# A change to a kernel

A Trainium2 kernel in Tile. Each change is traced through the code before it is run; then its result is given, and at the end why.

## The inputs

From the reference program:

~~~python
D_MODEL = 1024
BATCH = 1
SEQ = 1024
DEPTH = 1
DEC_BATCH = 8
DEC_SEQ = 4
PAST_LEN = 256
PAGE_SIZE = 128
D_ATTN = D_MODEL // 2
D_SSM = D_MODEL - D_ATTN
QK_DIM = 64
V_DIM = 2 * QK_DIM
N_HEADS = D_ATTN // V_DIM
N_BUCKETS = 32
MAX_DISTANCE = 128
SSM_GROUP = 16
N_SSM_GROUPS = D_SSM // SSM_GROUP
SSM_STATE = 64
Q_BLOCK = 128
EPS = 1e-6
NEG_INF = -1e30
QK_W = N_HEADS * 2 * QK_DIM
SPLITS = (QK_W, 2 * QK_W, 2 * QK_W + N_HEADS * V_DIM,
          2 * QK_W + N_HEADS * V_DIM + D_ATTN,
          2 * QK_W + N_HEADS * V_DIM + D_ATTN + D_SSM)
D_IN_PROJ = 2 * QK_W + N_HEADS * V_DIM + D_ATTN + 2 * D_SSM
kernel_name = "hymba_diffattn_s5_step"
~~~

## The kernel

This version passes the check below. Parts that the changes do not touch are left out, as marked.

~~~python
import math
from contextlib import ExitStack
import numpy as np
import concourse.bass as bass
import concourse.tile as tile
from concourse import mybir
F32 = mybir.dt.float32
F32R = mybir.dt.float32r
I32 = mybir.dt.int32
AF = mybir.ActivationFunctionType
OP = mybir.AluOpType
AX = mybir.AxisListType
D = 1024
S = 1024
NB = 8
NQ = 4
NTOK = S + NB * NQ
NT = 8
KT = 8
NH = 4
QD = 64
W = 512
NPAGE = 2
EPS = 1e-6
LAM_INIT = 0.8 - 0.6 * math.exp(0.0)
BIG = 1e30
NBUCK = 32
NG = 32
GC = 16
NP = 16
CH = 8
NK = S // CH
SPLITS = ((0, 352), (352, 352), (704, 352))
UC = 145
HC = 137
VW = 383
UNITS = ("M0 T0 C20 D0 U0 L0 W N0 M1 P0 C30 X U1 L1 C21 C32 S0 N1 C31 C22 U2 L2 O0 M2 G G U3 S1 G N2 L3 G O1 "
         "M3 G P1 G S2 N3 Q0 G G S3 Z1 G A0 G O2 Z0 B0 Z2 O3 H0 Z3 H1 G H2 G Y0 H3 Y1 Y2 Y3").split()
GAP = 12
DUE = 5
LATS = 2
LATT = 0.9
LATO = 5
CAP = 25
LATK = 1
# ... lines 46 to 50 left out
LATL = 2
LATA = 8
LATB = 2
LATC = 2
LATD = 3
KB = 2
SJ = 2
NBUF = 8
NMORE = 2
LEAD = 4
PARTS = (256, 256, 512)
ORDER = ((0, 1, 2, 3, 4, 5, 6, 7, -1), (0, 1, 2, 3, 4, 5, -1, 6, 7))
PK = {}
SP = {}
CN = {}
def _offsets(table, items):
    o = 0
    for name, n in items:
        table[name] = (o, o + n)
        o += n
    return o
PK_W = _offsets(PK, [("norm_g", 8), ("b_glu", 4), ("ssm_d", 4), ("q_g", 1), ("k_g", 1), ("subln", 1)])
SP_W = _offsets(SP, [("a_re", 16), ("a_im", 16), ("ldt", 16), ("h_re", 128), ("h_im", 128)])
CN_W = _offsets(CN, [("id", 128), ("comb", 32), ("sum4", 32), ("same", 8), ("sel", 2), ("eye", 16)])
HOT_W = VW + 1
BP_W = _offsets({}, [("rel", 4), ("lam", 256)])
def _bucket(d):
    if d < NBUCK // 2:
        return d
    return min(NBUCK - 1, NBUCK // 2 + int(math.log(d / 16) / math.log(128 / 16) * 16))
# ... lines 81 to 100 left out
def _distances():
    c = np.zeros((33, HOT_W), np.float32)
    for i in range(VW):
        d = 255 - i
        c[NBUCK if d < 0 else _bucket(d), i] = 1.0
    return c
class Kernel:
    def __init__(self, nc, tc, ctx, I, O):
        self.nc, self.tc, self.ctx, self.I, self.O = nc, tc, ctx, I, O
    def pool(self, name, bufs=1, **kw):
        return self.ctx.enter_context(self.tc.tile_pool(name=name, bufs=bufs, **kw))
    def mm(self, out, lhsT, rhs, start, stop):
        self.nc.tensor.matmul(out, lhsT, rhs, start=start, stop=stop)
    def acc(self):
        return self.ps.tile([128, 512], F32, name="acc", tag="acc", bufs=3)
    def sc(self):
        return self.ps.tile([128, 512], F32, name="sc", tag="sc", bufs=2)
    def tr(self):
        return self.ps.tile([128, 512], F32, name="tr", tag="tr", bufs=2)
    def pv(self):
        return self.ps.tile([128, 512], F32, name="pv", tag="pv", bufs=1)
    def big(self, name):
        return self.p.tile([128, 8 * UC], F32, name=name, tag="big", bufs=4)
    def small(self, name, n=8):
        return self.sm.tile([128, n], F32, name=name, tag="small%d" % n, bufs=16 if n < 64 else 3)
    def rsqrt(self, out, x, tmp):
        v = self.nc.vector
        v.tensor_scalar(tmp.bitcast(I32), x.bitcast(I32), 1, None, op0=OP.logical_shift_right)
        v.tensor_scalar(out.bitcast(I32), tmp.bitcast(I32), -1, 0x5F3759DF, op0=OP.mult, op1=OP.add)
        for _ in range(3):
            v.scalar_tensor_tensor(tmp, out, -0.5, out, op0=OP.mult, op1=OP.mult)
            v.tensor_tensor(tmp, tmp, x, op=OP.mult)
            v.scalar_tensor_tensor(out, tmp, 1.5, out, op0=OP.add, op1=OP.mult)
    def load_w(self, src, nk, more=0):
        nc = self.nc
        w = []
        for kt in range(nk):
            raw = self.raws.tile([128, W], F32, name="wraw", tag="wraw", bufs=3)
            s = src(kt)
            nc.sync.dma_start(raw.rearrange("p (s c) -> p s c", s=s.shape[1]) if len(s.shape) == 3 else raw, s)
            w.append(self.split_w(raw, kt < more))
        return w
    def split_w(self, raw, more=False):
        nc = self.nc
        ws = (self.fp if more else self.wp).tile([128, 2, W], F32R, name="ws", tag="ws", bufs=NMORE if more else 9)
        hi, lo = ws[:, 0, :], ws[:, 1, :]
        nc.scalar.activation(hi, raw, AF.Copy)
        if self.turn is not True:
            self.turn = 1 if not self.turn else 0
        (nc.vector if self.turn else nc.gpsimd).tensor_tensor(lo, raw, hi.bitcast(F32), op=OP.subtract)
        return hi, lo
    def stream_b(self, c0, first=0):
        nc, src = self.nc, self.I["w_in"]
        for half in range(first, 2):
            for k2 in range(KT // 2):
                raw = self.raws.tile([128, W], F32, name="wraw", tag="wraw", bufs=3)
                c = c0 + 256 * half
                nc.sync.dma_start(raw.rearrange("p (k c) -> p k c", k=2),
                                  src[256 * k2:256 * k2 + 256, c:c + 256].rearrange("(k p) c -> p k c", k=2))
                yield self.split_w(raw)
    def w_in_head(self, h):
        w = self.I["w_in"]
        return lambda kt: w[128 * kt:128 * kt + 128, 0:2048].rearrange(
            "p (s c) -> p s c", s=4)[:, :, 128 * h:128 * h + 128]
    def run(self):
        nc, tc = self.nc, self.tc
        self.turn = True
        self.p = self.pool("persist")
        self.sm = self.pool("small")
        self.ps = self.pool("psum", space=bass.MemoryType.PSUM)
        self.dr = self.pool("dram", space=bass.MemoryType.DRAM)
        self.raws = self.pool("raws")
        self.wp = self.pool("wp")
        p = self.p
        self.pk = p.tile([128, PK_W], F32, name="pk")
        nc.sync.dma_start(self.pk, self.I["pk"])
        self.proj = ExitStack()
        self.ap = self.proj.enter_context(tc.tile_pool(name="xt", bufs=1))
        with tc.tile_pool(name="ssm", bufs=1, side="right") as self.ss:
            self.first_phase()
        self.att = self.ctx.enter_context(tc.tile_pool(name="att", bufs=1, side="right", reuse_waits="tile"))
# ... lines 182 to 189 left out
    def mix(self, *lanes, until=False):
        lanes = [[g, share, 0.0] for g, share in lanes]
        main = lanes[0]
        while main in lanes if until else lanes:
            for lane in sorted(lanes, key=lambda l: l[2]):
                x = next(lane[0], -1)
                if x == -1:
# ... lines 197 to 206 left out
    def wait(self, since, span):
        while self.clock < since + span:
            yield None
    def pkc(self, name, i=0):
        a = PK[name][0] + i
        return self.pk[:, a:a + 1]
    def load_x(self, g):
        nc = self.nc
        cols = 384 if g < 2 else 288
        xs = self.xt[3 * g:3 * g + 3]
        for kt in range(KT):
            q = (self.tr, self.sc)[kt % 2]()
            for i, (x, n) in enumerate(xs):
                nc.tensor.transpose(q[:, 128 * i:128 * i + n], x[:, 128 * kt:128 * kt + 128], self.idn[0:n, 0:n])
            a = self.A[kt][:, :, 384 * g:384 * g + cols]
            nc.scalar.activation(a[:, 0, :], q[:, 0:cols], AF.Copy, scale=self.pkc("norm_g", kt))
            nc.vector.scalar_tensor_tensor(a[:, 1, :], q[:, 0:cols], self.pkc("norm_g", kt), a[:, 0, :].bitcast(F32),
                                           op0=OP.mult, op1=OP.subtract)
    def squares(self, g):
        for t in range(3 * g, 3 * g + 3):
            x, n = self.xt[t]
            self.nc.scalar.activation(x, x, AF.Square, accum_out=self.xv[0:n, t:t + 1])
    def cnc(self, name):
        a, b = CN[name]
        return self.cn[:, a:b]
    def stats(self):
        nc = self.nc
        xv = self.xv
        self.xr, self.xe, self.xh, tmp = (self.p.tile([128, 9], F32, name=n) for n in ("xr", "xe", "xh", "xtmp"))
        nc.vector.tensor_scalar(xv, xv, 1.0 / D, EPS, op0=OP.mult, op1=OP.add)
        nc.vector.tensor_scalar(self.xe, xv, EPS, None, op0=OP.mult)
        self.rsqrt(self.xr, xv, tmp)
        nc.vector.tensor_scalar(self.xh, self.xr, 0.5, None, op0=OP.mult)
    def spread(self):
        nc = self.nc
        self.R = self.ss.tile([128, NTOK], F32, name="R")
        dgs = self.ss.tile([128, 12 * NK], F32, name="diag", tag="X", bufs=1)[:, 0:NTOK]
        for t0 in range(0, 9, 3):
            r = self.tr()
            dg = dgs[:, 128 * t0:128 * t0 + (384 if t0 < 6 else 288)]
            w = 0
            for t in range(t0, t0 + 3):
                n = 128 if t < 8 else 32
                nc.vector.tensor_scalar(dg[:, w:w + n], self.idn[:, 0:n], self.xr[:, t:t + 1], None, op0=OP.mult)
                w += n
            self.mm(r[:, 0:w], self.ones, dg[:, 0:w], True, True)
            nc.scalar.activation(self.R[:, 128 * t0:128 * t0 + w], r[:, 0:w], AF.Copy)
    def b_chunk(self, w, m, n, ps):
        n0, nn = SPLITS[n]
        for kt in range(KT):
            c = 256 * (kt % 2) + 128 * (m % 2)
            wh, wl = (x[:, c:c + 128] for x in w[4 * (m // 2) + kt // 2])
            xh, xl = self.A[kt][:, 0, n0:n0 + nn], self.A[kt][:, 1, n0:n0 + nn]
            self.mm(ps, wh, xh, kt == 0, False)
            self.mm(ps, wh, xl, False, False)
            self.mm(ps, wl, xh, False, kt == KT - 1)
    def first_phase(self):
        self.u_d, self.U, self.E, self.H, self.z_d, self.z, self.gz, self.glus = {}, {}, {}, {}, {}, {}, {}, []
        self.zero = self.ss.tile([128, UC - NK], F32, name="zero")
        self.nc.gpsimd.memset(self.zero, 0.0)
        self.cn = self.p.tile([128, CN_W], F32, name="cn")
        nc = self.nc
        nc.sync.dma_start(self.cn, self.I["cn"])
        self.idn = self.cn[:, 0:128]
        self.A = [self.ap.tile([128, 2, NTOK], F32R, name="xt%d" % kt) for kt in range(KT)]
        self.xs = self.ap.tile([128, KT, 2, 32], F32R, name="xs")
        self.ones = self.ss.tile([128, 352], F32, name="ones", tag="gs", bufs=2)[:, 0:128]
        nc.gpsimd.memset(self.ones, 1.0)
        self.xv = self.p.tile([128, 9], F32, name="xv")
        nc.gpsimd.memset(self.xv, 1.0)
        self.xt = []
        spare = {"U": (8 * UC, 2), "St": (8 * UC, 1), "H": (8 * HC, 1), "BT": (1024, 2), "MT": (1024, 2), "E_re": (8 * NK, 1), "E_im": (8 * NK, 1)}
        raw = []
        src = self.I["w_in"]
        for t, tag in enumerate(("E_re", "E_im", "MT", "U", "U", "St", "H", "BT", "MT")):
            n = 128 if t < 8 else 32
            x = self.ss.tile([128, spare[tag][0]], F32, name="xtok", tag=tag, bufs=spare[tag][1])[0:n, 0:D]
# ... lines 284 to 291 left out
            if t == 4:
                self.sp = self.ss.tile([128, SP_W], F32, name="sp")
# ... lines 294 to 299 left out
        for n in range(3):
# ... lines 301 to 306 left out
            self.squares(n)
        self.wu += list(w)
        self.gs_d = {}
        gs = None
        unit = {"T": lambda i: self.stats(), "M": self.ssm_maps, "N": self.ssm_kernel, "D": lambda i: self.spread(), "U": self.u_store, "L": self.load_u, "P": self.phases,
                "Z": self.load_z, "Q": lambda i: self.load_wglu(), "A": lambda i: self.lam(), "B": lambda i: self.bias(), "H": self.load_gz, "Y": self.glu, "S": self.ssm_states, "O": self.ssm_out}
        with tc.manual_schedule(engines={mybir.EngineType.PE}):
            for c in UNITS:
                if c[0] == "W":
                    self.turn = None
                    wg = list(self.stream_b(2560))
                elif c[0] == "X":
                    for kt in range(KT):
                        self.nc.gpsimd.tensor_copy(self.xs[:, kt, :, :], self.A[kt][:, :, S:NTOK].bitcast(F32))
                    gs = self.gate(wg)
                elif c[0] == "C":
# ... lines 323 to 329 left out
    def gate(self, w):
        nc = self.nc
        for m in range(4):
            d = self.dr.tile([128, NTOK], F32, name="gsd%d" % m)
            for n, (n0, nn) in enumerate(SPLITS):
# ... lines 335 to 337 left out
                gs = self.ss.tile([128, 352], F32, name="gs", tag="gs", bufs=2)[:, 0:nn]
# ... lines 339 to 363 left out
    def u_store(self, m):
        nc = self.nc
        uT = self.uT[m]
        rp = self.R[:, 0:S].rearrange("p (k j) -> p j k", j=CH)
        rs = self.R[:, S:NTOK].rearrange("p (b j) -> p j b", j=NQ)
        nc.vector.tensor_tensor(uT[:, :, 0:NK], uT[:, :, 0:NK], rp, op=OP.mult)
        nc.vector.tensor_tensor(uT[:, 0:4, NK + 1:NK + 9], uT[:, 0:4, NK + 1:NK + 9], rs, op=OP.mult)
        nc.vector.tensor_tensor(uT[:, 4:8, NK + 9:NK + 17], uT[:, 4:8, NK + 9:NK + 17], rs, op=OP.mult)
        d = self.dr.tile([CH * 128, UC], F32, name="ud%d" % m)
        nc.sync.dma_start(d.rearrange("(j p) k -> p j k", j=CH)[:, ::-1], uT)
        self.u_d[m] = d
    def load_u(self, m):
        u = self.ss.tile([128, 8, UC], F32, name="U", tag="U", bufs=2)
        self.nc.sync.dma_start(u, self.u_d[m].rearrange("(p g) k -> p g k", g=8))
        self.U[m] = u
    def load_z(self, m):
# ... lines 380 to 382 left out
        for tag in (("U", "G"), ("St", "X"), ("U", "G"), ("H", None))[m]:
            if tag:
                t = self.ss.tile([128, tags[tag][0]], F32R, name="z", tag=tag, bufs=tags[tag][1])
            else:
                t = self.p.tile([128, 8 * UC], F32R, name="z", tag="big", bufs=4)
# ... lines 388 to 392 left out
    def load_wglu(self):
        self.wgl = self.load_w(lambda kt: self.I["w_glu"][128 * kt:128 * kt + 128, :], 4)
        self.hb = self.p.tile([128, 4], F32, name="hb")
        a, b = PK["b_glu"]
        self.nc.vector.tensor_scalar(self.hb, self.pk[:, a:b], 0.5, None, op0=OP.mult)
        self.os_d = self.dr.tile([4 * 128, NTOK], F32, name="osd")
    def load_gz(self, mo):
        nc = self.nc
        gz = self.gz[mo] = self.big("gz")[:, 0:NTOK]
        nc.sync.dma_start(gz, self.gs_d[mo])
        z = self.big("z")[:, 0:NTOK]
        nc.vector.tensor_tensor(z, self.z[mo][0].bitcast(F32), self.z[mo][1].bitcast(F32), op=OP.add)
        nc.gpsimd.tensor_tensor(gz, gz, z, op=OP.mult)
# ... lines 406 to 410 left out
        accs = [self.acc()[:, 0:nn] for n0, nn in SPLITS]
# ... lines 412 to 428 left out
    def cmul(self, eng, o_re, o_im, a_re, a_im, b_re, b_im, t1, t2, eng2=None):
        eng2 = eng2 or eng
        eng.tensor_tensor(o_re, a_re, b_re, op=OP.mult)
        eng.tensor_tensor(t1, a_im, b_im, op=OP.mult)
        eng.tensor_tensor(o_re, o_re, t1, op=OP.subtract)
        eng2.tensor_tensor(o_im, a_re, b_im, op=OP.mult)
        eng2.tensor_tensor(t2, a_im, b_re, op=OP.mult)
        eng2.tensor_tensor(o_im, o_im, t2, op=OP.add)
    def ssm_tables(self):
        nc, ss = self.nc, self.ss
        v, g = nc.vector, nc.gpsimd
        def col(name):
            a, b = SP[name]
            return self.sp[:, a:b]
        def t16(name, n=1):
            return ss.tile([128, n, 16], F32, name=name)
# ... lines 445 to 449 left out
        tb = ss.tile([128, 2 * 4 * 9 * 16], F32, name="bt", tag="G", bufs=2)
# ... lines 451 to 488 left out
        for x in (A_re, A_im):
            y = ss.tile([128, 9, 32], F32, name="P%d" % len(self.P))
# ... lines 491 to 510 left out
        bb_re, bb_im = ss.tile([128, 16, 16], F32, name="bb_re"), ss.tile([128, 16, 16], F32, name="bb_im")
        u1 = tb[:, 0:256].rearrange("p (t c) -> p t c", t=16)
        u2 = tb[:, 256:512].rearrange("p (t c) -> p t c", t=16)
        def bc(x):
            return x.rearrange("p (t o) -> p t o", o=1).to_broadcast([128, 16, 16])
        B = ss.tile([128, 8, 128], F32, name="B", tag="MT", bufs=2).rearrange("p g f -> p (g f)")[:, 0:512]
# ... lines 517 to 522 left out
        self.fin = ss.tile([128, 32], F32, name="fin")
        self.fins = ss.tile([128, 2, 16, NB], F32, name="fins")
        a4r, a4i = (x[:, 4][:, :, None].to_broadcast([128, 16, NB]) for x in (A_re, A_im))
        h_re, h_im = (col(n).rearrange("p (t b) -> p t b", t=16) for n in ("h_re", "h_im"))
        ft = ss.tile([128, 256], F32, name="ft", tag="kb", bufs=KB)
        f1, f2 = (ft[:, o:o + 128].rearrange("p (t b) -> p t b", t=16) for o in (0, 128))
        self.cmul(g, self.fins[:, 0], self.fins[:, 1], h_re, h_im, a4r, a4i, f1, f2)
    def phases(self, hf):
        v, ss = self.nc.vector, self.ss
        hs = slice(8 * hf, 8 * hf + 8)
        E_re = ss.tile([128, 8, NK], F32, name="E_re", tag="E_re", bufs=1)
        E_im = ss.tile([128, 8, NK], F32, name="E_im", tag="E_im", bufs=1)
        v.tensor_copy(E_re[:, :, 0], self.ec[:, 3, hs])
        v.tensor_copy(E_im[:, :, 0], self.es[:, 3, hs])
        tb = ss.tile([128, 12 * NK], F32, name="et", tag="X", bufs=1)
# ... lines 538 to 544 left out
    def sp_cols(self, name, m):
        a, b = SP[name]
        return self.sp[:, a:b].rearrange("p (t c) -> p t c", t=16)[:, 4 * m:4 * m + 4, :]
    def ssm_maps(self, m):
        nc, ss = self.nc, self.ss
# ... lines 550 to 555 left out
        def four(x, n):
            return x[:, :, None, :].to_broadcast([128, 4, n, 16])
        def pw(x, lo, n):
            return x[:, lo:lo + n, ts].rearrange("p j t -> p t j")[:, :, :, None].to_broadcast([128, 4, n, 16])
# ... lines 560 to 563 left out
        G = ss.tile([128, 2, 4, 9, 16], F32, name="G", tag="G", bufs=2)
# ... lines 565 to 567 left out
        G = ss.tile([128, 8, 9, 16], F32, name="G", tag="G", bufs=2)
        C = ss.tile([128, 2, 8, 16], F32, name="C", tag="kb", bufs=KB)
# ... lines 570 to 578 left out
        bd = ss.tile([128, 8, 32], F32, name="bd", tag="kb", bufs=KB)
# ... lines 580 to 584 left out
    def ssm_kernel(self, m):
        nc, ss = self.nc, self.ss
        v, g = nc.vector, nc.gpsimd
        w, G, bd = self.maps[m]
        BT = ss.tile([128, 8, 2, 64], F32, name="BT", tag="BT", bufs=2)
# ... lines 590 to 598 left out
        kk = ss.tile([128, 16, 16], F32, name="kk", tag="kb", bufs=KB)
# ... lines 600 to 602 left out
        kd = self.dr.tile([128, 256], F32, name="kd%d" % m)
        nc.sync.dma_start(kd, kk.rearrange("p j c -> p (j c)"))
        MT = ss.tile([128, 8, 128], F32, name="MT", tag="MT", bufs=2)
# ... lines 606 to 609 left out
    def ssm_states(self, m):
        nc, ss = self.nc, self.ss
# ... lines 612 to 614 left out
        U = self.U[m]
        G, BT, MT = self.maps[m]
        St = ss.tile([128, 2, 4, UC], F32, name="St", tag="St", bufs=1)
# ... lines 618 to 625 left out
        e4 = slice(4 * (m % 2), 4 * (m % 2) + 4)
        er, ei = (x[:, e4, :] for x in self.E[m // 2])
        sr, si = St[:, 0, :, 0:NK], St[:, 1, :, 0:NK]
        X = ss.tile([128, 3, 4, NK], F32, name="X", tag="X", bufs=1)
# ... lines 630 to 640 left out
        H = ss.tile([128, 8, HC], F32, name="H", tag="H", bufs=1)
# ... lines 642 to 645 left out
        for g2, ps in enumerate(halves):
# ... lines 647 to 649 left out
        for g2, ps in enumerate(halves):
            g.tensor_tensor(H[64:128, g2::2, 1:NK + 1], X[ps, 1], x3[ps], op=OP.add)
        g.tensor_copy(self.fin[:, 8 * m:8 * m + 8], H[:, :, NK])
        for r, n in ((0, "h_re"), (1, "h_im")):
            for g2, ps in enumerate(halves):
                g.tensor_copy(H[halves[r], g2::2, NK + 1:HC], col(n)[ps])
        g.tensor_tensor(self.fins[:, :, ts, :], self.fins[:, :, ts, :], St[:, :, :, NK + 9:UC], op=OP.add)
        if m == 3:
# ... lines 658 to 660 left out
    def ssm_out(self, m):
        nc = self.nc
        U, H = self.U[m], self.H[m]
        G, BT, MT = self.maps[m]
        Z = self.big("Z")[:, 0:8 * HC].rearrange("p (g k) -> p g k", g=8)
# ... lines 666 to 675 left out
        d = self.dr.tile([128, CH * HC], F32, name="zd%d" % m)
        nc.scalar.dma_start(d, Z.rearrange("p g k -> p (g k)"))
        self.z_d[m] = d
    def lam(self):
# ... lines 680 to 684 left out
        nc.sync.dma_start(hot, self.I["hot"])
        pr = self.small("lampr", 128)
        l = bp[:, NH:NH + 256].rearrange("p (i j d) -> p i j d", i=2, j=2)
        v.tensor_tensor(pr.rearrange("p (i d) -> p i d", i=2), l[:, :, 0], l[:, :, 1], op=OP.mult)
        s = self.p.tile([128, 4], F32, name="lams")
        v.tensor_reduce(s[:, 0:2], pr.rearrange("p (i d) -> p i d", i=2), axis=AX.X, op=OP.add)
        nc.scalar.activation(s[:, 0:2], s[:, 0:2], AF.Exp)
        self.neglam = s[:, 2:3]
        v.tensor_tensor(s[:, 2:3], s[:, 1:2], s[:, 0:1], op=OP.subtract)
        v.tensor_scalar(s[:, 2:3], s[:, 2:3], LAM_INIT, None, op0=OP.subtract)
        self.gains = self.p.tile([128, 2], F32, name="gains")
        v.tensor_scalar(self.gains[:, 0:1], self.pkc("q_g"), -(QD ** -0.5), None, op0=OP.mult)
        v.tensor_scalar(self.gains[:, 1:2], self.pkc("subln"), 1.0 - LAM_INIT, None, op0=OP.mult)
        rn = self.big("rn")[0:64, 0:128].rearrange("p (h c) -> p h c", h=NH)
        nc.gpsimd.memset(rn[32:33], BIG)
        rel = bp[0:32, 0:NH][:, :, None].to_broadcast([32, NH, 32])
        v.tensor_scalar(rn[0:32], rel, -1.0, None, op0=OP.mult)
        self.bias_in = rn, hot
    def bias(self):
# ... lines 704 to 708 left out
        vb = self.big("vb")[:, 0:VW + 1]
        nc.scalar.activation(vb, q[:, 0:VW + 1], AF.Copy)
        d = self.dr.tile([128, VW + 1], F32, name="tbd")
        nc.sync.dma_start(d, vb)
        self.cb = self.p.tile([128, NH], F32, name="cb")
        row = lambda h: d.offset + 32 * (VW + 1) * h
        self.bias_near = lambda h, r: bass.AP(tensor=d.tensor, offset=row(h) + 127 - r, ap=[[VW, 32], [1, 256]])
        nc.sync.dma_start(self.cb, bass.AP(tensor=d.tensor, offset=d.offset, ap=[[0, 128], [32 * (VW + 1), NH]]))
        self.bias_rows = lambda h: bass.AP(tensor=d.tensor, offset=row(h) + 127, ap=[[0, 32], [VW, 4], [1, 132]])
    def start_heads(self):
        nc = self.nc
        self.qz = self.att.tile([128, 272], F32, name="qz")
        self.wz = self.att.tile([128, NPAGE, 288], F32, name="wz")
        nc.gpsimd.memset(self.qz, 0.0)
        nc.gpsimd.memset(self.wz, 0.0)
        self.oSa = self.att.tile([128, NH, 2, 32], F32R, name="oSa")
        self.sampled = False
        self.oT_d = [self.dr.tile([128, S], F32, name="otd%d" % h) for h in range(NH)]
    def pt(self, name, dt=F32R):
        return self.att.tile([128, 1536], dt, name=name, tag="pt", bufs=6)
    def norm_qk(self, accs, n, ve):
        nc = self.nc
        v = nc.vector
        k = len(accs)
        ss = self.small("qss")
        qn = self.att.tile([128, 2, 256], F32, name="qn", tag="qn", bufs=2)
        for i, a in enumerate(accs):
            for c in range(4):
                nc.scalar.activation(qn[0:n, i, 64 * c:64 * c + 64], a[0:n, 64 * c:64 * c + 64], AF.Square,
                                     accum_out=ss[0:n, 4 * i + c:4 * i + c + 1])
        x = self.small("qx")
        for i in range(k):
            v.tensor_scalar(x[0:n, 4 * i:4 * i + 4], ss[0:n, 4 * i:4 * i + 4], 1.0 / QD, ve[i], op0=OP.mult, op1=OP.add)
        r, t = self.small("qr"), self.small("qt")
        self.rsqrt(r[0:n, 0:4 * k], x[0:n, 0:4 * k], t[0:n, 0:4 * k])
        for i, a in enumerate(accs):
            v.tensor_tensor(qn[0:n, i].rearrange("p (c d) -> p c d", d=QD), a[0:n, 0:256].rearrange("p (c d) -> p c d", d=QD),
                            r[0:n, 4 * i:4 * i + 4][:, :, None].to_broadcast([n, 4, QD]), op=OP.mult)
        return qn
    def project(self, w):
        nc = self.nc
        due = self.due
        for h in range(NH):
            st = {"ga": {}, "PT": {}, "V": {}, "kept": {}, "out": set()}
            self.heads.append(st)
            for j in range(4):
                vo = st["V"][j] = self.att.tile([128, 2, 128], F32, name="vo", tag="vo", bufs=5)
                ga = st["ga"][j] = self.att.tile([128, 2, 128], F32, name="ga", tag="ga", bufs=3)
                accs = [None, None]
                for i, kt in sorted(((i, kt) for i in (0, 1) for kt in range(KT)),
                                    key=lambda x: x[1] + x[0] * (LEAD if j == 3 else KT)):
                    t = 2 * j + i
                    if kt == 0:
                        accs[i] = self.acc()
                    a = accs[i]
                    xh, xl = (self.A[kt][:, z, 128 * t:128 * t + 128] for z in (0, 1))
                    self.mm(a, xh, w[kt][0], kt == 0, False)
                    self.mm(a, xh, w[kt][1], False, False)
                    self.mm(a, xl, w[kt][0], False, kt == KT - 1)
                    yield 0.64
# ... lines 769 to 771 left out
                    if kt < KT - 1:
                        continue
                    nc.scalar.activation(vo[:, i, :], a[:, 256:384], AF.Copy, scale=self.xr[:, t:t + 1])
                    if j == SJ and i == 0:
                        qn = self.project_sample(h, w, st)
                        yield 3.4
                        due.append((self.clock + DUE, lambda h=h, qn=qn, st=st: self.keep_sample(h, qn, st)))
                qn = self.norm_qk(accs, 128, [self.xe[:, 2 * j + i:2 * j + i + 1] for i in range(2)])
                for i in (0, 1):
                    self.silu(ga[:, i, :], accs[i][:, 384:512], self.xh[:, 2 * j + i:2 * j + i + 1])
                due.append((self.clock + DUE, lambda h=h, j=j, qn=qn, vo=vo, st=st: self.keep_qkv(h, j, qn, vo, st)))
            if h + 1 < NH:
                w = self.load_w(self.w_in_head(h + 1), KT)
                yield from self.wait(self.clock, GAP)
    def silu(self, out, x, half_r):
        e = self.small("silu", 128)[0:out.shape[0]]
        self.nc.scalar.activation(e, x, AF.Tanh, scale=half_r)
        self.nc.vector.scalar_tensor_tensor(out, e, 1.0, x, op0=OP.add, op1=OP.mult)
    def keep_qkv(self, h, j, qn, vo, st):
        nc = self.nc
        v, g = nc.vector, nc.gpsimd
        pt = st["PT"][j] = self.pt("pt")
        nc.sync.dma_start(self.O["v_p"][256 * j:256 * j + 256, 128 * h:128 * h + 128].rearrange("(i p) c -> p i c", i=2), vo)
        qk = self.tr()
        for x in range(2):
            for i in range(2):
                nc.tensor.transpose(qk[:, 256 * x + 128 * i:256 * x + 128 * i + 128], qn[:, i, 128 * x:128 * x + 128], self.idn)
        q, k = qk[:, 0:256], qk[:, 256:512]
        kf = self.att.tile([128, 256], F32, name="kf", tag="kf", bufs=1)
        half = [slice(64 * c, 64 * c + 64) for c in range(2)]
        with self.tc.high_priority(HP2):
            for c, ps in enumerate(half):
                hi, lo, kk = (pt[:, 512 * z + 256 * c:512 * z + 256 * c + 256] for z in range(3))
                ot = half[1 - c]
                nc.scalar.activation(hi[ps], q[ps], AF.Copy, scale=self.gains[ps, 0:1])
                v.tensor_copy(hi[ot], hi[ps].bitcast(F32))
                v.scalar_tensor_tensor(lo[ps], q[ps], self.gains[ps, 0:1], hi[ps].bitcast(F32), op0=OP.mult, op1=OP.subtract)
                v.tensor_copy(lo[ot], lo[ps].bitcast(F32))
                nc.scalar.activation(kk[half[0]], k[ps], AF.Copy, scale=self.pkc("k_g")[ps])
                v.scalar_tensor_tensor(kk[half[1]], k[ps], self.pkc("k_g")[ps], kk[half[0]].bitcast(F32), op0=OP.mult, op1=OP.subtract)
            nc.scalar.activation(kf, k, AF.Copy, scale=self.pkc("k_g"))
        nc.sync.dma_start(self.O["kT"][h, :, 256 * j:256 * j + 256], kf)
        st["kept"][j] = self.clock
    def project_sample(self, h, w, st):
        nc = self.nc
        v, g = nc.vector, nc.gpsimd
        a = self.acc()
        self.mm_sample(a, lambda kt: self.xs[:, kt], w, range(KT))
        s = self.att.tile([32, W], F32, name="ssum", tag="ssum", bufs=1)
        nc.scalar.activation(s, a[32:64, :], AF.Copy)
        v.tensor_tensor(s, a[0:32, :], s, op=OP.add)
        r = self.xr[0:32, 8:9]
        st["vs"] = vs = self.att.tile([32, 128], F32, name="vs", tag="vs", bufs=2)
        st["gas"] = self.att.tile([32, 128], F32, name="gas", tag="gas", bufs=2)
        nc.scalar.activation(vs, s[:, 256:384], AF.Copy, scale=r)
        nc.sync.dma_start(self.O["v_s"][:, 128 * h:128 * h + 128], vs)
        self.silu(st["gas"], s[:, 384:512], self.xh[0:32, 8:9])
        return self.norm_qk([s], 32, [self.xe[0:32, 8:9]])
    def mm_sample(self, a, x, w, kts):
        for kt in kts:
            y = x(kt).rearrange("p z t -> p (z t)")
            self.mm(a[0:64, :], y, w[kt][0], kt == kts[0], False)
            self.mm(a[0:64, :], y, w[kt][1], False, kt == kts[-1])
    def keep_sample(self, h, qn, st):
        nc = self.nc
        q = self.tr()
        for i in range(2):
            nc.tensor.transpose(q[:, 32 * i:32 * i + 32], qn[0:32, 0, 128 * i:128 * i + 128], self.idn[0:32, 0:32])
        qz = self.qz.rearrange("p (w f) -> p w f", w=2)[:, :, 0:128].rearrange("p w (l f) -> p w l f", l=4)
        for c in range(2):
            ps = slice(64 * c, 64 * c + 64)
            nc.vector.tensor_scalar(qz[ps, :, :, 4 * c:4 * c + 4], q[ps, 0:32].rearrange("p (w l q) -> p w l q", w=2, l=4),
                                    self.gains[ps, 0:1], None, op0=OP.mult)
        ks = st["ks"] = self.att.tile([128, 32], F32, name="ks", tag="ks", bufs=2)
        nc.scalar.activation(ks, q[:, 32:64], AF.Copy, scale=self.pkc("k_g"))
        nc.sync.dma_start(self.O["kT"][h, :, S:NTOK], ks)
    def attention(self):
        later = []
        for h in range(NH):
            tb = self.att.tile([128, 256], F32, name="TB", tag="TB", bufs=2)
            for r in range(0, 128, 32):
                self.nc.sync.dma_start(tb[r:r + 32, :], self.bias_near(h, r))
            for j in range(4):
                while not (len(self.heads) > h and j in self.heads[h]["kept"]):
                    yield None
                st = self.heads[h]
                yield from self.wait(st["kept"][j], LATK)
                job = {"tb": tb}
                for i in (0, 1):
                    wv = yield from self.scores(h, st, 2 * j + i, job)
                    now = later[:]
                    del later[:]
                    for t, f in now:
                        yield from self.wait(0.0, t)
                        yield from f(later)
                    qb = 2 * j + i
                    later.append((self.clock + LATS + 0.4 * (qb + 1), lambda l, a=(h, st, qb, job, wv): self.values(l, *a)))
            while later:
                t, f = later.pop(0)
                yield from self.wait(0.0, t)
                yield from f(later)
            self.attended = h
    def scores(self, h, st_h, qb, job):
        nc = self.nc
        v = nc.vector
        PT = st_h["PT"]
        j, i = qb // 2, qb % 2
        if i == 0:
            job["ls"] = self.small("ls")
        ls = job["ls"]
        nb = qb + 1
        L = 128 * nb
        st, mn = [], self.small("mn")
        for c in range(2):
            s = self.big("s")
# ... lines 887 to 890 left out
            for k0 in range(0, L, 512):
# ... lines 892 to 901 left out
                for a0, a1 in ((0, far), (far, kn)):
# ... lines 903 to 910 left out
                    v.tensor_tensor_reduce(out=s[:, k0 + a0:k0 + a1], in0=q[:, a0:a1], in1=bias, op0=OP.add, op1=OP.min,
                                           scale=1.0, scalar=last, accum_out=m)
                    last = m
                    seg += 1
                yield 0.43 * kn / 512
            nc.scalar.activation(s[:, 0:L], s[:, 0:L], AF.Exp, bias=last, scale=-1.0, accum_out=ls[:, 2 * i + c:2 * i + c + 1])
        cf = ls[:, 4 + i:5 + i]
        v.reciprocal(cf, ls[:, 2 * i + 1:2 * i + 2])
# ... lines 919 to 922 left out
    def values(self, later, h, st_h, qb, job, wv):
# ... lines 924 to 930 left out
        for b0 in range(0, nb, 4):
# ... lines 932 to 935 left out
            wt = self.att.tile([128, 512], F32, name="wt", tag="wt", bufs=2)
            with self.tc.high_priority(HP1):
                nc.scalar.activation(wt[:, 0:128 * bn], q[:, 0:128 * bn], AF.Copy)
            wts.append(wt)
            yield 0.08 * bn
# ... lines 941 to 943 left out
            if kb % 2 or kb == nb - 1:
                yield 0.43
        if i == 1:
            self.attn_norm(later, h, st_h, qb // 2, job)
    def attn_norm(self, later, h, st_h, j, job):
        nc = self.nc
        v = nc.vector
        ls = job["ls"]
        pv = job["pv"][:, 0:256].rearrange("p (i c) -> p i c", i=2)
        o = self.att.tile([128, 2, 128], F32, name="o", tag="o", bufs=1)
        s2 = self.small("s2")
        for i in range(2):
            nc.scalar.activation(o[:, i, :], pv[:, i, :], AF.Square, accum_out=s2[:, i:i + 1])
        l1 = ls[:, 0:4].rearrange("p (i c) -> p i c", c=2)[:, :, 0]
        v.scalar_tensor_tensor(s2[:, 2:4], l1, EPS, l1, op0=OP.mult, op1=OP.mult)
        v.scalar_tensor_tensor(s2[:, 0:2], s2[:, 0:2], 1.0 / 128, s2[:, 2:4], op0=OP.mult, op1=OP.add)
        self.rsqrt(s2[:, 4:6], s2[:, 0:2], s2[:, 6:8])
        v.tensor_tensor(s2[:, 4:6], s2[:, 4:6], self.xh[:, 2 * j:2 * j + 2], op=OP.mult)
        for i in range(2):
            v.scalar_tensor_tensor(o[:, i, :], pv[:, i, :], s2[:, 4 + i:5 + i], st_h["ga"][j][:, i, :], op0=OP.mult, op1=OP.mult)
        later.append((self.clock + LATO, lambda l: self.attn_out(h, st_h, j, o)))
    def attn_out(self, h, st_h, j, o):
        nc = self.nc
        q = self.tr()
        for i in range(2):
            nc.tensor.transpose(q[:, 128 * i:128 * i + 128], o[:, i, :], self.idn)
        if h < NH - 1:
            ot = self.att.tile([128, 256], F32, name="ot", tag="ot", bufs=1)
            nc.scalar.activation(ot, q[:, 0:256], AF.Copy, scale=self.gains[:, 1:2])
            nc.sync.dma_start(self.oT_d[h][:, 256 * j:256 * j + 256], ot)
        else:
            hi, lo = st_h["PT"][j][:, 0:256], st_h["PT"][j][:, 256:512]
            nc.scalar.activation(hi, q[:, 0:256], AF.Copy, scale=self.gains[:, 1:2])
            nc.vector.scalar_tensor_tensor(lo, q[:, 0:256], self.gains[:, 1:2], hi.bitcast(F32), op0=OP.mult, op1=OP.subtract)
        st_h["out"].add(j)
        yield 0.16
    def cached(self, src):
        t = self.att.tile([128, NPAGE, 128], F32, name="cached", tag="cached", bufs=NBUF)
        for j, x in enumerate(src):
            self.nc.sync.dma_start(t[:, j, :], x)
        return t
    def page(self, i):
        return self.nc.sync.value_load(self.pt_i[0:1, i:i + 1], min_val=0, max_val=self.I["cache_k"].shape[0] - 1)
    def sample_attend(self):
        nc = self.nc
        v, g = nc.vector, nc.gpsimd
        self.pt_i = self.p.tile([1, NB * NPAGE], I32, name="pages")
        nc.sync.dma_start(self.pt_i, self.I["pages"])
# ... lines 992 to 994 left out
        for h in range(NH):
            keys = [self.cached([ck[bass.ds(page[b * NPAGE + j], 1), h].rearrange("a c t -> (a c) t")
                                 for j in range(NPAGE)]) for b in range(NB)]
            bias = self.att.tile([128, 164], F32, name="sbias", tag="sbias", bufs=1)
            nc.sync.dma_start(bias[:, 0:132], self.bias_rows(h))
            new = bias[:, 132:164]
            v.tensor_tensor(new.rearrange("p (b q) -> p b q", b=NB), same[:, :, None].to_broadcast([128, NB, NQ]),
                            bias[:, None, 128:132].to_broadcast([128, NB, NQ]), op=OP.add)
            while not (len(self.heads) > h and "ks" in self.heads[h]):
                yield None
            st = self.heads[h]
# ... lines 1006 to 1014 left out
            sp = self.att.tile([128, 288], F32, name="sp", tag="sp", bufs=1)
            sl = self.small("sl")
            last = 3e38
            for i, (o, n, x) in enumerate(((0, 128, self.cb[:, h:h + 1].to_broadcast([128, 128])),
                                           (128, 128, bias[:, 0:128]), (256, 32, new))):
                v.tensor_tensor_reduce(out=sp[:, o:o + n], in0=q[:, o:o + n], in1=x, op0=OP.add, op1=OP.min, scale=1.0,
                                       scalar=last, accum_out=sl[:, i:i + 1])
                last = sl[:, i:i + 1]
            nc.scalar.activation(sp, sp, AF.Exp, bias=last, scale=-1.0, accum_out=sl[:, 3:4])
            v.reciprocal(sl[:, 4:5], sl[:, 3:4])
            v.scalar_tensor_tensor(sl[:, 5:6], sel[:, 1:2], self.neglam, sel[:, 0:1], op0=OP.mult, op1=OP.add)
# ... lines 1026 to 1033 left out
            v.tensor_copy(self.wz.rearrange("p j (b f) -> p j b f", b=NB)[:, :, :, 0:NQ],
                          q[:, 0:64].rearrange("p (j b q) -> p j b q", j=NPAGE, b=NB))
            wn = self.small("wn", 128)[0:32, 0:32]
            v.tensor_copy(wn, q[0:32, 64:96])
            yield 0.2
# ... lines 1039 to 1047 left out
            yield 1.2
            ob = self.small("ob", 128)
            nc.scalar.activation(ob, q[:, 0:128], AF.Copy)
            yield from self.wait(self.clock, LATC)
            o = q[0:32, 128:256]
            self.mm(o, sum4, ob, True, True)
            yield 0.2
            ob = self.small("ob2", 128)[0:32]
            s2 = self.small("s2")[0:32]
            nc.scalar.activation(ob, o, AF.Square, accum_out=s2[:, 0:1])
            v.tensor_scalar(s2[:, 1:2], s2[:, 0:1], 1.0 / 128, EPS, op0=OP.mult, op1=OP.add)
            self.rsqrt(s2[:, 2:3], s2[:, 1:2], s2[:, 3:4])
            v.tensor_tensor(s2[:, 2:3], s2[:, 2:3], self.xh[0:32, 8:9], op=OP.mult)
            v.scalar_tensor_tensor(ob, o, s2[:, 2:3], st["gas"], op0=OP.mult, op1=OP.mult)
            yield from self.wait(self.clock, LATD)
            q = self.tr()[:, 0:32]
            nc.tensor.transpose(q, ob, self.idn[0:32, 0:32])
            hi, lo = (self.oSa[:, h, z, :] for z in (0, 1))
            nc.scalar.activation(hi, q, AF.Copy, scale=self.gains[:, 1:2])
            v.scalar_tensor_tensor(lo, q, self.gains[:, 1:2], hi.bitcast(F32), op0=OP.mult, op1=OP.subtract)
            yield 0.1
        self.sampled = True
    def finish(self):
        self.fp = self.ctx.enter_context(self.tc.tile_pool(name="fin", bufs=1, reuse_waits="tile"))
        self.oS = self.fp.tile([128, 4, 2, 32], F32R, name="oS")
        self.o = [self.fp.tile([128, 2, S], F32R, name="o%d" % i) for i in range(7)]
        self.mix((self.out_proj(), 1.0), (self.attn, RATE2), (self.smp, RATE2))
    def reload(self, c0, n):
        for i in (3, 4, 5, 6, 0, 1, 2):
            src = self.oT_d[i] if i < 3 else self.os_d[128 * (i - 3):128 * (i - 3) + 128]
            self.split_o(src[:, c0:c0 + n], self.o[i][:, :, c0:c0 + n])
    def split_o(self, src, o):
        nc = self.nc
        raw = o[:, 1].bitcast(F32)
        nc.sync.dma_start(raw, src)
        nc.scalar.activation(o[:, 0], raw, AF.Copy)
        nc.vector.tensor_tensor(o[:, 1], raw, o[:, 0].bitcast(F32), op=OP.subtract)
    def out_proj(self):
        nc = self.nc
# ... lines 1087 to 1094 left out
        for half in range(2):
            col = 512 * half
            w = self.load_w(lambda kt: self.I["w_out"][128 * kt:128 * kt + 128, col:col + 512], KT, NMORE * half)
            for n in (PARTS if not half else ()):
                self.reload(c0, n)
                c0 += n
            if not half:
                self.split_s()
            for t in ORDER[half]:
# ... lines 1104 to 1111 left out
                if t < 0:
                    self.mm_sample(a, lambda kt: (self.oSa if kt < 4 else self.oS)[:, kt % 4], w, order)
                    y = self.att.tile([32, W], F32, name="y2", tag="ssum", bufs=1)
# ... lines 1115 to 1131 left out
    def split_s(self):
        raw = self.small("oraw", 128).rearrange("p (i t) -> p i t", i=4)
        self.nc.sync.dma_start(raw, self.os_d.rearrange("(i p) t -> p i t", i=4)[:, :, S:NTOK])
        hi, lo = self.oS[:, :, 0], self.oS[:, :, 1]
        self.nc.scalar.activation(hi, raw, AF.Copy)
        self.nc.vector.tensor_tensor(lo, raw, hi.bitcast(F32), op=OP.subtract)
    def z_views(self, zr):
        z = zr.rearrange("p (i k) -> p i k", i=CH)
        return z[:, :, 0:NK], z[:, 0:NQ, NK + 1:HC]
    def z_split(self, zr, hi, lo):
        nc = self.nc
        zp, zs = self.z_views(zr)
        for x, a, b, n in ((zp, 0, S, CH), (zs, S, NTOK, NQ)):
            h, l = (y[:, a:b].rearrange("p (k i) -> p i k", i=n) for y in (hi, lo))
            nc.scalar.activation(h, x, AF.Copy)
            nc.vector.tensor_tensor(l, x, h.bitcast(F32), op=OP.subtract)
OUTS = {"y": (NTOK, D), "kT": (NH, 128, NTOK), "v_p": (S, 512), "v_s": (32, 512),
# ... lines 1149 to 1159 left out
    def turned(v):
        return v.reshape((4, 8, 16) + v.shape[1:]).swapaxes(1, 2).reshape(v.shape)
# ... lines 1162 to 1166 left out
    def cols(v):
        return v.reshape(-1, 128).T
    def rows(v):
        return np.broadcast_to(v.reshape(1, -1), (128, v.size))
# ... lines 1171 to 1179 left out
    def pairs(v):
        return v.reshape((NP, 2) + v.shape[1:])
# ... lines 1182 to 1195 left out
def _build(arrays):
    import concourse.bacc as bacc
    nc = bacc.Bacc("TRN2", target_bir_lowering=False, num_devices=1)
    I = {n: nc.dram_tensor("in_" + n, a.shape, mybir.dt.from_np(a.dtype), kind="ExternalInput").ap()
         for n, a in arrays.items()}
    O = {n: nc.dram_tensor("out_" + n, s, F32, kind="ExternalOutput").ap() for n, s in OUTS.items()}
    with tile.TileContext(nc) as tc:
        with ExitStack() as ctx:
            Kernel(nc, tc, ctx, I, O).run()
    return nc
def _outputs(r):
    f = np.ascontiguousarray
    y = r["out_y"]
    k = r["out_kT"].transpose(2, 0, 1)
    sp, st = r["out_ssm_p"], r["out_ssm_s"]
    hp = [f(sp[64 * i:64 * i + 64].T.reshape(1, 1, NG, 64)) for i in range(2)]
    hs = [f(st[:, i].reshape(2, 64, NP, NB).transpose(3, 2, 0, 1).reshape(1, NB, NG, 64)) for i in range(2)]
    return (f(y[:S].reshape(1, S, D)), f(y[S:].reshape(NB, NQ, D)),
            f(k[:S].reshape(1, 1, S, NH, 128)), f(r["out_v_p"].reshape(1, 1, S, NH, 128)),
            f(k[S:].reshape(1, NB, NQ, NH, 128)), f(r["out_v_s"].reshape(1, NB, NQ, NH, 128)),
            hp[0], hp[1], hs[0], hs[1])
def kernel(**inputs):
    from concourse.bass_utils import run_bass_kernel_spmd
    arrays = _arrays({k: np.asarray(v) for k, v in inputs.items()})
    nc = _build(arrays)
    r = run_bass_kernel_spmd(nc, [{"in_" + n: a for n, a in arrays.items()}], core_ids=[0])
    return _outputs(r.results[0])
~~~

## The check

Each version is built for the chip and then run in the instruction-level simulator with its race detector on. The run must end, and the outputs must be finite and agree with the reference within bounds. A version can fail by a data race, a semaphore race, a deadlock, NaN or inf, wrong values, a read of memory that it has not written, or a refusal by the build. The simulator fills memory that was never written with NaN and refuses most reads of bytes that still belong to an earlier tile. Tile gives a tile its slot at its first write; tiles of one tag take their slots in the order in which the code first writes them, while other ready work may be reordered; a deadlock over slots is found when the kernel is built.

## Change 1, to the kernel above

~~~diff
--- before.py
+++ after.py
@@ -123,14 +123,9 @@
         return self.p.tile([128, 8 * UC], F32, name=name, tag="big", bufs=4)
     def small(self, name, n=8):
         return self.sm.tile([128, n], F32, name=name, tag="small%d" % n, bufs=16 if n < 64 else 3)
-    def rsqrt(self, out, x, tmp):
-        v = self.nc.vector
-        v.tensor_scalar(tmp.bitcast(I32), x.bitcast(I32), 1, None, op0=OP.logical_shift_right)
-        v.tensor_scalar(out.bitcast(I32), tmp.bitcast(I32), -1, 0x5F3759DF, op0=OP.mult, op1=OP.add)
-        for _ in range(3):
-            v.scalar_tensor_tensor(tmp, out, -0.5, out, op0=OP.mult, op1=OP.mult)
-            v.tensor_tensor(tmp, tmp, x, op=OP.mult)
-            v.scalar_tensor_tensor(out, tmp, 1.5, out, op0=OP.add, op1=OP.mult)
+    def rsqrt(self, out, x):
+        g = self.nc.gpsimd
+        g.tensor_tensor(out, x, self.mhalf[0:x.shape[0]].to_broadcast(list(x.shape)), op=OP.pow)
     def load_w(self, src, nk, more=0):
         nc = self.nc
         w = []
@@ -232,10 +227,10 @@
     def stats(self):
         nc = self.nc
         xv = self.xv
-        self.xr, self.xe, self.xh, tmp = (self.p.tile([128, 9], F32, name=n) for n in ("xr", "xe", "xh", "xtmp"))
+        self.xr, self.xe, self.xh = (self.p.tile([128, 9], F32, name=n) for n in ("xr", "xe", "xh"))
         nc.vector.tensor_scalar(xv, xv, 1.0 / D, EPS, op0=OP.mult, op1=OP.add)
-        nc.vector.tensor_scalar(self.xe, xv, EPS, None, op0=OP.mult)
-        self.rsqrt(self.xr, xv, tmp)
+        nc.vector.tensor_scalar(self.xe, xv, EPS * QD, None, op0=OP.mult)
+        self.rsqrt(self.xr, xv)
         nc.vector.tensor_scalar(self.xh, self.xr, 0.5, None, op0=OP.mult)
     def spread(self):
         nc = self.nc
@@ -273,6 +268,8 @@
         self.ones = self.ss.tile([128, 352], F32, name="ones", tag="gs", bufs=2)[:, 0:128]
         nc.gpsimd.memset(self.ones, 1.0)
         self.xv = self.p.tile([128, 9], F32, name="xv")
+        self.mhalf = self.p.tile([128, 1], F32, name="mhalf")
+        nc.gpsimd.memset(self.mhalf, -0.5)
         nc.gpsimd.memset(self.xv, 1.0)
         self.xt = []
         spare = {"U": (8 * UC, 2), "St": (8 * UC, 1), "H": (8 * HC, 1), "BT": (1024, 2), "MT": (1024, 2), "E_re": (8 * NK, 1), "E_im": (8 * NK, 1)}
@@ -692,9 +689,10 @@
         self.neglam = s[:, 2:3]
         v.tensor_tensor(s[:, 2:3], s[:, 1:2], s[:, 0:1], op=OP.subtract)
         v.tensor_scalar(s[:, 2:3], s[:, 2:3], LAM_INIT, None, op0=OP.subtract)
-        self.gains = self.p.tile([128, 2], F32, name="gains")
-        v.tensor_scalar(self.gains[:, 0:1], self.pkc("q_g"), -(QD ** -0.5), None, op0=OP.mult)
-        v.tensor_scalar(self.gains[:, 1:2], self.pkc("subln"), 1.0 - LAM_INIT, None, op0=OP.mult)
+        self.gains = self.p.tile([128, 3], F32, name="gains")
+        v.tensor_scalar(self.gains[:, 0:1], self.pkc("q_g"), -1.0, None, op0=OP.mult)
+        v.tensor_scalar(self.gains[:, 1:2], self.pkc("subln"), (1.0 - LAM_INIT) * math.sqrt(128.0), None, op0=OP.mult)
+        v.tensor_scalar(self.gains[:, 2:3], self.pkc("k_g"), QD ** 0.5, None, op0=OP.mult)
         rn = self.big("rn")[0:64, 0:128].rearrange("p (h c) -> p h c", h=NH)
         nc.gpsimd.memset(rn[32:33], BIG)
         rel = bp[0:32, 0:NH][:, :, None].to_broadcast([32, NH, 32])
@@ -736,11 +734,10 @@
             for c in range(4):
                 nc.scalar.activation(qn[0:n, i, 64 * c:64 * c + 64], a[0:n, 64 * c:64 * c + 64], AF.Square,
                                      accum_out=ss[0:n, 4 * i + c:4 * i + c + 1])
-        x = self.small("qx")
-        for i in range(k):
-            v.tensor_scalar(x[0:n, 4 * i:4 * i + 4], ss[0:n, 4 * i:4 * i + 4], 1.0 / QD, ve[i], op0=OP.mult, op1=OP.add)
-        r, t = self.small("qr"), self.small("qt")
-        self.rsqrt(r[0:n, 0:4 * k], x[0:n, 0:4 * k], t[0:n, 0:4 * k])
+        r = self.small("qr")
+        e4 = lambda x: x[0:n, 0:4 * k].rearrange("p (i c) -> p i c", c=4)
+        nc.gpsimd.tensor_tensor(e4(r), e4(ss), ve[0:n, :, None].to_broadcast([n, k, 4]), op=OP.add)
+        self.rsqrt(r[0:n, 0:4 * k], r[0:n, 0:4 * k])
         for i, a in enumerate(accs):
             v.tensor_tensor(qn[0:n, i].rearrange("p (c d) -> p c d", d=QD), a[0:n, 0:256].rearrange("p (c d) -> p c d", d=QD),
                             r[0:n, 4 * i:4 * i + 4][:, :, None].to_broadcast([n, 4, QD]), op=OP.mult)
@@ -776,7 +773,7 @@
                         qn = self.project_sample(h, w, st)
                         yield 3.4
                         due.append((self.clock + DUE, lambda h=h, qn=qn, st=st: self.keep_sample(h, qn, st)))
-                qn = self.norm_qk(accs, 128, [self.xe[:, 2 * j + i:2 * j + i + 1] for i in range(2)])
+                qn = self.norm_qk(accs, 128, self.xe[:, 2 * j:2 * j + 2])
                 for i in (0, 1):
                     self.silu(ga[:, i, :], accs[i][:, 384:512], self.xh[:, 2 * j + i:2 * j + i + 1])
                 due.append((self.clock + DUE, lambda h=h, j=j, qn=qn, vo=vo, st=st: self.keep_qkv(h, j, qn, vo, st)))
@@ -807,9 +804,9 @@
                 v.tensor_copy(hi[ot], hi[ps].bitcast(F32))
                 v.scalar_tensor_tensor(lo[ps], q[ps], self.gains[ps, 0:1], hi[ps].bitcast(F32), op0=OP.mult, op1=OP.subtract)
                 v.tensor_copy(lo[ot], lo[ps].bitcast(F32))
-                nc.scalar.activation(kk[half[0]], k[ps], AF.Copy, scale=self.pkc("k_g")[ps])
-                v.scalar_tensor_tensor(kk[half[1]], k[ps], self.pkc("k_g")[ps], kk[half[0]].bitcast(F32), op0=OP.mult, op1=OP.subtract)
-            nc.scalar.activation(kf, k, AF.Copy, scale=self.pkc("k_g"))
+                nc.scalar.activation(kk[half[0]], k[ps], AF.Copy, scale=self.gains[ps, 2:3])
+                v.scalar_tensor_tensor(kk[half[1]], k[ps], self.gains[ps, 2:3], kk[half[0]].bitcast(F32), op0=OP.mult, op1=OP.subtract)
+            nc.scalar.activation(kf, k, AF.Copy, scale=self.gains[:, 2:3])
         nc.sync.dma_start(self.O["kT"][h, :, 256 * j:256 * j + 256], kf)
         st["kept"][j] = self.clock
     def project_sample(self, h, w, st):
@@ -826,7 +823,7 @@
         nc.scalar.activation(vs, s[:, 256:384], AF.Copy, scale=r)
         nc.sync.dma_start(self.O["v_s"][:, 128 * h:128 * h + 128], vs)
         self.silu(st["gas"], s[:, 384:512], self.xh[0:32, 8:9])
-        return self.norm_qk([s], 32, [self.xe[0:32, 8:9]])
+        return self.norm_qk([s], 32, self.xe[:, 8:9])
     def mm_sample(self, a, x, w, kts):
         for kt in kts:
             y = x(kt).rearrange("p z t -> p (z t)")
@@ -843,7 +840,7 @@
             nc.vector.tensor_scalar(qz[ps, :, :, 4 * c:4 * c + 4], q[ps, 0:32].rearrange("p (w l q) -> p w l q", w=2, l=4),
                                     self.gains[ps, 0:1], None, op0=OP.mult)
         ks = st["ks"] = self.att.tile([128, 32], F32, name="ks", tag="ks", bufs=2)
-        nc.scalar.activation(ks, q[:, 32:64], AF.Copy, scale=self.pkc("k_g"))
+        nc.scalar.activation(ks, q[:, 32:64], AF.Copy, scale=self.gains[:, 2:3])
         nc.sync.dma_start(self.O["kT"][h, :, S:NTOK], ks)
     def attention(self):
         later = []
@@ -947,7 +944,7 @@
             self.attn_norm(later, h, st_h, qb // 2, job)
     def attn_norm(self, later, h, st_h, j, job):
         nc = self.nc
-        v = nc.vector
+        v, g = nc.vector, nc.gpsimd
         ls = job["ls"]
         pv = job["pv"][:, 0:256].rearrange("p (i c) -> p i c", i=2)
         o = self.att.tile([128, 2, 128], F32, name="o", tag="o", bufs=1)
@@ -955,10 +952,10 @@
         for i in range(2):
             nc.scalar.activation(o[:, i, :], pv[:, i, :], AF.Square, accum_out=s2[:, i:i + 1])
         l1 = ls[:, 0:4].rearrange("p (i c) -> p i c", c=2)[:, :, 0]
-        v.scalar_tensor_tensor(s2[:, 2:4], l1, EPS, l1, op0=OP.mult, op1=OP.mult)
-        v.scalar_tensor_tensor(s2[:, 0:2], s2[:, 0:2], 1.0 / 128, s2[:, 2:4], op0=OP.mult, op1=OP.add)
-        self.rsqrt(s2[:, 4:6], s2[:, 0:2], s2[:, 6:8])
-        v.tensor_tensor(s2[:, 4:6], s2[:, 4:6], self.xh[:, 2 * j:2 * j + 2], op=OP.mult)
+        v.scalar_tensor_tensor(s2[:, 2:4], l1, 128 * EPS, l1, op0=OP.mult, op1=OP.mult)
+        g.tensor_tensor(s2[:, 0:2], s2[:, 0:2], s2[:, 2:4], op=OP.add)
+        self.rsqrt(s2[:, 4:6], s2[:, 0:2])
+        g.tensor_tensor(s2[:, 4:6], s2[:, 4:6], self.xh[:, 2 * j:2 * j + 2], op=OP.mult)
         for i in range(2):
             v.scalar_tensor_tensor(o[:, i, :], pv[:, i, :], s2[:, 4 + i:5 + i], st_h["ga"][j][:, i, :], op0=OP.mult, op1=OP.mult)
         later.append((self.clock + LATO, lambda l: self.attn_out(h, st_h, j, o)))
@@ -1055,9 +1052,9 @@
             ob = self.small("ob2", 128)[0:32]
             s2 = self.small("s2")[0:32]
             nc.scalar.activation(ob, o, AF.Square, accum_out=s2[:, 0:1])
-            v.tensor_scalar(s2[:, 1:2], s2[:, 0:1], 1.0 / 128, EPS, op0=OP.mult, op1=OP.add)
-            self.rsqrt(s2[:, 2:3], s2[:, 1:2], s2[:, 3:4])
-            v.tensor_tensor(s2[:, 2:3], s2[:, 2:3], self.xh[0:32, 8:9], op=OP.mult)
+            g.tensor_scalar(s2[:, 1:2], s2[:, 0:1], 128 * EPS, None, op0=OP.add)
+            self.rsqrt(s2[:, 2:3], s2[:, 1:2])
+            g.tensor_tensor(s2[:, 2:3], s2[:, 2:3], self.xh[0:32, 8:9], op=OP.mult)
             v.scalar_tensor_tensor(ob, o, s2[:, 2:3], st["gas"], op0=OP.mult, op1=OP.mult)
             yield from self.wait(self.clock, LATD)
             q = self.tr()[:, 0:32]
~~~

### Trace

1. Inventory, in the diff's order.
   - `rsqrt(out, x)`: seven Vector instructions become one GpSimd `tensor_tensor` with `OP.pow` against `self.mhalf`; the `tmp` argument goes.
   - `stats`: tile `xtmp` is dropped and `xe` gains a factor QD.
   - `first_phase`: new `mhalf` [128,1] in `persist`, memset to -0.5 on GpSimd.
   - `lam`: `gains` grows from 2 to 3 columns with new constants.
   - `norm_qk`: `qx` and `qt` go (tag `small8`), `r` is filled by a GpSimd add then pow in place, and `ve` becomes an AP instead of a list; both callers change.
   - `keep_qkv`, `keep_sample`: `k_g` is replaced by `gains[:, 2:3]`.
   - `attn_norm`: constants change, and the add and the `xh` product move to GpSimd.
   - `sample_attend`: the same for `s2`.

2. Values, q and k. The old input to the root was ss/64 + EPS·xv; the new one is ss + 64·EPS·xv. That is exactly 64 times as large, so the new r is the old r divided by 8. For q, the old gain -(64^-0.5) = -1/8 is replaced by -1.0: (r/8)·(-1) equals r·(-1/8). For k, `QD ** 0.5` = 8 cancels the 1/8. Does any printed reader of `qn` still use the raw `k_g`? The readers are `kk[half[0]]`, `kk[half[1]]`, `kf` and `ks`; all four now use `gains[..., 2:3]`. `hi`, `lo` and `qz` use column 0. Cached keys are dotted with `qz`, whose scale is unchanged. No scale is left over.

3. Values, sub-layer norm. Old: s2/128 + EPS·l1². New: s2 + 128·EPS·l1², which is 128 times as large, so the root is smaller by sqrt(128). `gains[:, 1:2]` takes `math.sqrt(128.0)`. Its printed readers are `attn_out` (both branches) and the end of `sample_attend`. The sample path adds `128 * EPS` to the raw sum, the same factor. The two paths sharing column 1 therefore agree with each other and with the old product.

4. `xr` and `xh`. `stats` keeps xv = sum/1024 + EPS, then pow(-0.5), so `xr` is the old value without Newton error. `xh` still halves it. `xe` with the extra 64 is read in print only by the two `norm_qk` calls. Any other use in left-out lines, or any left-out caller of `rsqrt` with three arguments, cannot be seen.

5. Could pow meet a zero or a negative? `xv` starts from `memset(self.xv, 1.0)`, so column 8 on partitions 32 to 127 is 1/1024 + EPS, positive. ss is a sum of squares plus a positive term. l1 is a sum of exponentials shifted by the extreme value, so l1² · 128·EPS is positive. In the sample path 128·EPS itself is positive. No infinity arises from a zero base.

6. Shapes. `stats`: x [128,9], `mhalf[0:128]` [128,1] broadcast to [128,9]. `norm_qk`, prompt: n=128, k=2; `e4(ss)` is [128,2,4] and `ve[0:n, :, None]` is [128,2,1] broadcast to [128,2,4]. This holds for j=0 (columns 0:2), j=2 (4:6) and j=3 (6:8). Sample: k=1, `xe[:, 8:9][0:32]` becomes [32,1,1] broadcast to [32,1,4], and r is [32,4]. `attn_norm`: [128,2]. The sample `s2`: [32,1] against [32,1]. All agree in count and start partition 0.

7. Engine and memory. The Trainium skill's PSUM page says GpSimd cannot touch PSUM. Is any new GpSimd operand in PSUM? `ss`, `r`, `s2` come from `small`, in pool `sm`, which is SBUF; `xe`, `xh`, `xv`, `xr`, `mhalf` come from `persist`. The PSUM operands `pv`, `o` and `a` stay on Scalar and Vector. All are fp32 on 4-byte columns. Whether the build takes `pow` in a GpSimd two-tensor instruction is not stated by the Trainium skill; nothing printed excludes it, and dtype and shape are plain.

8. In-place and partial writes. `self.rsqrt(r[...], r[...])` reads and writes the same elements one for one, with no shift, so no element is read after another's result overwrote it. In `ss` the squares write 4·i+c for i<k, c<4, exactly the columns 0:4k that `e4(ss)` reads. In `attn_norm`, columns 0:2 are written by the two `accum_out`, 2:4 by `l1`, 4:6 by pow; columns 6:8 are no longer written and no longer read. In the sample path, column 1 is written before column 2, and column 3 is not read any more.

9. `mhalf` and `gains` before their first read. The memset stands in `first_phase` ahead of the token loads, and `stats` runs later as a unit (`"T"`), so the write precedes in program order and Tile tracks the dependence. `gains` column 2 is written in `lam` beside column 0, and each instruction group that now reads column 2 already read column 0 (`hi[ps]`, `qz`). No reader moves ahead of the writer.

10. Cross-engine order. Chain in `norm_qk`: Scalar accumulators, GpSimd add, GpSimd pow, Vector `tensor_tensor`. Are the two consecutive GpSimd instructions safe? The skill's GPSIMD page warns of partitions written by a different core. Here the second reads the same partitions, so core k reads only what core k wrote; the tile-tracked dependence covers it as well. The chain in `attn_norm` (Vector, GpSimd ×3, Vector) has the same form, tracked through tile `s2`. No manual semaphore is touched; the PE manual schedule sees no added PE instruction.

11. Slots. `small8` has 16 slots. Per `norm_qk` the count goes from four tiles to two, so fewer allocations compete. First writes stay in code order: `qss` by Scalar, then `qr` by GpSimd, which waits on `qss`. No tile now lives past a request that needs its slot, and no new circular wait appears.

12. Space. `persist` loses `xtmp` (36 bytes) and gains `mhalf` (4) and one column of `gains` (4). There is no growth even with padding.

13. Quadrants. `scalar_tensor_tensor(kk[half[1]], k[ps], self.gains[ps, 2:3], kk[half[0]]...)` for c=1 has its pointer scalar at partition 64 and an SBUF tensor at 0. The replaced `self.pkc("k_g")[ps]` also started at 64, in SBUF, so the start partitions of the instruction are unaltered. The hang rule needs two SBUF tensor inputs, and `k` is in PSUM, so this is not such an instruction.

14. Weighing. Scales cancel, every operand is SBUF and written first, and slots loosen. The riskiest new access is the GpSimd `pow` with `mhalf` broadcast; `nc.gpsimd.memset(self.mhalf, -0.5)` closes its data. The residue is whether the build takes `pow` there, and unseen readers of `xe`. A pass is the forecast, with a build refusal as the leading alternative.

Verdict before the run: it passes the check (chance of passing: 87 in 100).

### Result

The version passed the check. It also gave the right result on a Trainium2 chip.

## Why change 1 passed

A near version was refused by the build:

~~~text
AssertionError: tensor_scalar on nc.gpsimd: op0=add and op1=pow must each be one of bypass, add, subtract, mult, max, min, is_equal, is_gt, is_ge, is_le, is_lt, the Pool engine's TENSOR_SCALAR op set (neuron-cc: NCC_IXCG966 "Instruction engine check failed (Pool)"; a bit-vector op pair is a Vector-engine-only form there, NCC_IBIR766). not_equal and the bit-vector ops run on nc.vector.tensor_scalar; divide, pow, mod and abs_max on neither engine's tensor_scalar
  line 321, in first_phase: unit[c[0]](int(c[1]))
[cut]
~~~

From that version to this one (the hunks that bear on the fault; 2 others are left out):

~~~diff
--- before.py
+++ after.py
@@ -124,6 +124,7 @@
     def small(self, name, n=8):
         return self.sm.tile([128, n], F32, name=name, tag="small%d" % n, bufs=16 if n < 64 else 3)
-    def rsqrt(self, out, x, add=0.0):
-        self.nc.gpsimd.tensor_scalar(out, x, add, -0.5, op0=OP.add, op1=OP.pow)
+    def rsqrt(self, out, x):
+        g = self.nc.gpsimd
+        g.tensor_tensor(out, x, self.mhalf[0:x.shape[0]].to_broadcast(list(x.shape)), op=OP.pow)
     def load_w(self, src, nk, more=0):
         nc = self.nc
@@ -268,4 +269,6 @@
         nc.gpsimd.memset(self.ones, 1.0)
         self.xv = self.p.tile([128, 9], F32, name="xv")
+        self.mhalf = self.p.tile([128, 1], F32, name="mhalf")
+        nc.gpsimd.memset(self.mhalf, -0.5)
         nc.gpsimd.memset(self.xv, 1.0)
         self.xt = []
@@ -733,6 +736,7 @@
                                      accum_out=ss[0:n, 4 * i + c:4 * i + c + 1])
         r = self.small("qr")
-        for i in range(k):
-            self.rsqrt(r[0:n, 4 * i:4 * i + 4], ss[0:n, 4 * i:4 * i + 4], ve[i])
+        e4 = lambda x: x[0:n, 0:4 * k].rearrange("p (i c) -> p i c", c=4)
+        nc.gpsimd.tensor_tensor(e4(r), e4(ss), ve[0:n, :, None].to_broadcast([n, k, 4]), op=OP.add)
+        self.rsqrt(r[0:n, 0:4 * k], r[0:n, 0:4 * k])
         for i, a in enumerate(accs):
             v.tensor_tensor(qn[0:n, i].rearrange("p (c d) -> p c d", d=QD), a[0:n, 0:256].rearrange("p (c d) -> p c d", d=QD),
@@ -950,6 +954,6 @@
         l1 = ls[:, 0:4].rearrange("p (i c) -> p i c", c=2)[:, :, 0]
         v.scalar_tensor_tensor(s2[:, 2:4], l1, 128 * EPS, l1, op0=OP.mult, op1=OP.mult)
-        for i in range(2):
-            self.rsqrt(s2[:, 4 + i:5 + i], s2[:, i:i + 1], s2[:, 2 + i:3 + i])
+        g.tensor_tensor(s2[:, 0:2], s2[:, 0:2], s2[:, 2:4], op=OP.add)
+        self.rsqrt(s2[:, 4:6], s2[:, 0:2])
         g.tensor_tensor(s2[:, 4:6], s2[:, 4:6], self.xh[:, 2 * j:2 * j + 2], op=OP.mult)
         for i in range(2):
@@ -1049,5 +1053,6 @@
             s2 = self.small("s2")[0:32]
             nc.scalar.activation(ob, o, AF.Square, accum_out=s2[:, 0:1])
-            self.rsqrt(s2[:, 2:3], s2[:, 0:1], 128 * EPS)
+            g.tensor_scalar(s2[:, 1:2], s2[:, 0:1], 128 * EPS, None, op0=OP.add)
+            self.rsqrt(s2[:, 2:3], s2[:, 1:2])
             g.tensor_tensor(s2[:, 2:3], s2[:, 2:3], self.xh[0:32, 8:9], op=OP.mult)
             v.scalar_tensor_tensor(ob, o, s2[:, 2:3], st["gas"], op0=OP.mult, op1=OP.mult)
~~~

The easiest place to break was the engine form of the inverse root. The near version wrote `self.nc.gpsimd.tensor_scalar(out, x, add, -0.5, op0=OP.add, op1=OP.pow)`, and the build refused it. By the message, each op of a Pool `tensor_scalar` must be in a listed set; `add` is listed, `pow` is not, and `pow` is on neither engine's `tensor_scalar`. The message names the op pair and a call in `first_phase`; the likely first caller is unit `T0`, whose `stats` calls `rsqrt`.

This version keeps `pow` on GpSimd in the two-tensor form: `g.tensor_tensor(out, x, self.mhalf[0:x.shape[0]].to_broadcast(list(x.shape)), op=OP.pow)`. The exponent comes from `nc.gpsimd.memset(self.mhalf, -0.5)`, which stands before `stats`. The added term, formerly fused, becomes its own legal instruction: two `tensor_tensor` adds, and `g.tensor_scalar(s2[:, 1:2], s2[:, 0:1], 128 * EPS, None, op0=OP.add)`, whose only op is in the listed set.

Values hold because scales cancel: the inverse roots are smaller by factors of 8 and of sqrt(128), and `gains` makes up for them with -1.0 in place of -1/8, `QD ** 0.5` and `math.sqrt(128.0)`. The new Pool operands are in SBUF, as the PSUM page requires. That two-tensor `pow` is accepted is shown by this run and the chip result.

The trace in hindsight. Steps 2 and 3 (scales cancel), 7 (Pool operands in SBUF) and 9 (`mhalf` written first) carried the forecast. Step 1 is false: "seven Vector instructions" were 2 + 3·3 = 11. Step 7 left the real risk, legality of `pow` on GpSimd, as an unclosed guess; the result settles that the build and the chip accept it in `tensor_tensor` with a broadcast operand. It never checked that the one Pool `tensor_scalar` which the diff adds has a permitted op. Step 4 could not see left-out readers of `xe` or left-out callers of `rsqrt`; the pass speaks against a harmful one. Step 13 did not weigh the VectorE page's NCC_IBIR297 rule on start partitions, which counts pointer scalars; those starts, 64 and 0, were in the kernel before the change.

To carry over. When a power is moved to GpSimd, check the op against the set allowed for that instruction form: the message refuses `pow` in `tensor_scalar`, while `tensor_tensor` with a memset exponent tile passed here.
